# A change to a kernel

A Trainium2 kernel in raw Bass. Each change is traced through the code before it is run; then its result is given, and at the end why.

## The inputs

From the reference program:

~~~python
D_MODEL = 1024
BATCH = 1
SEQ = 256
DEPTH = 2
N_EVEN = (DEPTH + 1) // 2
N_ODD = DEPTH // 2
NORM_EPS = 1e-6
D_FF = 2816
CONV_WIDTH = D_MODEL // 2
CONV_GROUPS = 8
CONV_TAPS = 3
RWKV_WIDTH = D_MODEL - CONV_WIDTH
RWKV_HEAD = 64
RWKV_HEADS = RWKV_WIDTH // RWKV_HEAD
DECAY_RANK = 32
ICLR_RANK = 32
GATE_RANK = 96
RWKV_GN_EPS = 64e-5
RWKV_SHIFT_COLS = 3 * RWKV_WIDTH + DECAY_RANK + ICLR_RANK + GATE_RANK
EVEN_IN = 3 * CONV_WIDTH + RWKV_SHIFT_COLS
_RWKV_SPLITS = (RWKV_WIDTH, 2 * RWKV_WIDTH, 3 * RWKV_WIDTH,
                3 * RWKV_WIDTH + DECAY_RANK, 3 * RWKV_WIDTH + DECAY_RANK + ICLR_RANK)
MLA_HEADS = 8
Q_RANK = 384
KV_RANK = 256
NOPE_DIM = 128
ROPE_DIM = 64
V_DIM = 128
QK_DIM = NOPE_DIM + ROPE_DIM
ODD_IN = Q_RANK + KV_RANK + ROPE_DIM
ROPE_THETA = 10000.0
Q_BLOCK = 128
ATTN_SCALE = QK_DIM ** -0.5
DEPTH_2 = 1
CHUNK = 64
D_CONV = 512
CONV_WIDTH_2 = 31
N_HEADS = 8
HEAD_DIM = 64
D_ATTN = N_HEADS * HEAD_DIM
D_MIX = D_CONV + D_ATTN
EPS = 1e-6
def setup_inputs(seed=0):
    out = dict(first_inputs(seed))
    for name, value in second_inputs(seed + 1).items():
        if name != "x":
            out[name + "_2"] = value
    return out
def setup_inputs(seed=0):
    import zlib
    import numpy as np
    out = dict(_drawn_inputs(seed))
    spreads = {}
    factors = {'rwkv_w_up': 3.009,
     'rwkv_k_k': 4.663,
     'rwkv_k_a': 7.826,
     'rwkv_ln_w': 8.0,
     'rwkv_ln_b': 5.745,
     'mla_q_a_norm': 8.0,
     'mla_kv_a_norm': 8.0,
     'mla_q_norm': 8.0,
     'mla_k_norm': 8.0,
     'ffn1_norm_2': 3.399,
     'conv_b_2': 3.432,
     'conv_ln_b_2': 7.648,
     'out_norm_conv_2': 12.328,
     'ffn2_norm_2': 4.72,
     'mix_norm_2': 3.93,
     'conv_ln_g_2': 4.027,
     'out_norm_attn_2': 8.0}
    for name, (base, spread) in spreads.items():
        noise = np.random.default_rng([zlib.crc32(name.encode()), seed]).standard_normal(out[name].shape)
        drawn = base * np.exp(spread * noise) if base else spread * noise
        out[name] = __import__('jax').numpy.asarray(drawn.astype(out[name].dtype))
    for name, factor in factors.items():
        out[name] = (out[name] * factor).astype(out[name].dtype)
    return out
~~~

## The kernel

This version passes the check below. Parts that the changes do not touch are left out, as marked.

~~~python
from contextlib import ExitStack
import numpy as np
import concourse.bass as bass
from concourse import mybir
F32 = mybir.dt.float32
F32R = mybir.dt.float32r
I32 = mybir.dt.int32
ALU = mybir.AluOpType
ACT = mybir.ActivationFunctionType
X = mybir.AxisListType.X
P = 128
T = 256
D = 1024
KD = D // P
# ... lines 15 to 26 left out
LOG_W = float(np.exp(-0.5))
# ... lines 28 to 42 left out
    def done(self, instruction, name):
        self.finished += 1
        assert self.value[name] == self.finished, (name, self.value[name], self.finished)
        instruction.then_inc(self.sem, 1)
LEVELS = (2, 4, 8, 16, 32)
CONST_COLS = {}
# ... lines 49 to 84 left out
PARAM_COLS = {}
# ... lines 86 to 123 left out
def blocks(w, cols=P):
# ... lines 125 to 129 left out
def weight_units(a):
# ... lines 131 to 141 left out
    def ffn(gate, up, down):
# ... lines 143 to 199 left out
def build(nc, units_gu, units_dn, x_in, positions, constants, params, low_rank, final_gain, out, stages=STAGES):
    first_pair, n_units = [], 0
# ... lines 202 to 205 left out
    with ExitStack() as ctx:
# ... lines 207 to 215 left out
        h_hi, h_lo = sb("h_hi", [P, KD, T], F32R), sb("h_lo", [P, KD, T], F32R)
        silu = sb("silu", [P, 2, T])
# ... lines 218 to 232 left out
        banks = ctx.enter_context(nc.psum_tensor("banks", [P, 8, 512], F32))
        def const(name, n=P):
            return cst[0:n, CONST_COLS[name]]
        def pcol(name, i=0, n=P, at=0):
            c = PARAM_COLS[name].start + i
            return par[at:at + n, c:c + 1]
# ... lines 239 to 263 left out
        def landed(eng, sems, pair, p):
            eng.wait_ge(sems[p], 16 * (pair + 1))
# ... lines 266 to 268 left out
        def hi_gu(act, pair, p):
            landed(act, gu_landed, pair, p)
            count(act, gu_used, 2 * pair + p - 1)
            nc.scalar.copy(gu_hi[:, p, :], raw_gu[:, p, :]).then_inc(gu_hi_ready, 1)
        def hi_dn(act, pair, p, n=DN):
# ... lines 274 to 276 left out
        def lo_gu(dve, pair, p):
            dve.wait_ge(gu_hi_ready, 2 * pair + p + 1)
            nc.vector.tensor_tensor(gu_lo[:, p, :], raw_gu[:, p, :], gu_hi[:, p, :].bitcast(F32),
                                    ALU.subtract).then_inc(gu_lo_ready, 1)
        def lo_dn(dve, pair, p, n=DN):
            dve.wait_ge(dn_hi_ready, 2 * pair + p + 1)
            count(dve, dn_lo_ready, 2 * pair + p)
            nc.vector.tensor_tensor(dn_lo[:, p, 0:n], raw_dn[:, p, 0:n], dn_hi[:, p, 0:n].bitcast(F32),
                                    ALU.subtract).then_inc(dn_lo_ready, 1)
        def lo_dn_pool(pool, pair, p, n=DN):
            pool.wait_ge(dn_hi_ready, 2 * pair + p + 1)
            count(pool, dn_lo_ready, 2 * pair + p)
            nc.gpsimd.tensor_tensor(dn_lo[:, p, 0:n], raw_dn[:, p, 0:n], dn_hi[:, p, 0:n].bitcast(F32),
                                    ALU.subtract).then_inc(dn_lo_ready, 1)
# ... lines 291 to 301 left out
        def h_hi_act(act, s):
            for b in range(4):
                act.wait_ge(xT_ready, 4 * s + b + 1)
                for i in range(2):
                    k = 2 * b + i
                    ins = nc.scalar.activation(h_hi[:, k, :], banks[:, first_bank(s) + b, i * T:(i + 1) * T], ACT.Copy,
                                               scale=pcol("norms", s * KD + k))
# ... lines 309 to 313 left out
        def squares_act(act, s, t, loaded=False):
            if t == 0 and not loaded:
                nc.scalar.preload_act_table_set("natural_log_exp_and_others")
            if s == 0:
                act.wait_ge(x_loaded[t], 16)
            else:
                act.wait_ge(x_ready, 4 * s - 2 + 2 * t)
            nc.scalar.activation(xn[:, t, :], x[:, t, :], ACT.Square,
                                 accum_out=sumsq[:, t:t + 1]).then_inc(squares_ready, 1)
        def inverse_root_act(act, s):
# ... lines 324 to 327 left out
            nc.scalar.activation(rstd[:, :], rstd[:, :], ACT.Exp, scale=-0.5).then_inc(rstd_ready, 1)
# ... lines 329 to 366 left out
        def add_to_x(dve, s):
            if s + 1 < len(stages) and stages[s] != "ffn":
                lo_gu(dve, first_pair[s + 1], 0)
            if stages[s] == "ffn":
                dve.wait_ge(half_ready, ffn_index(s) + 1)
            elif stages[s] == "fox":
                wait(dve, FX, "act", "rs_conv")
                wait(dve, FX, "dve", ("attn", 3))
            scale = rstd_half if stages[s] == "ffn" else FST["rs_conv"] if stages[s] == "fox" else None
            for t in range(2):
                for c in range(2):
                    if 2 * t + c < 3:
                        dve.wait_ge(quarters_summed, 3 * s + 2 * t + c + 1)
                    else:
                        dve.wait_ge(gu_used if stages[s] == "even" else dn_used, last_unit[s])
                    nc.vector.scalar_tensor_tensor(
                        out=x[:, t, c * 512:(c + 1) * 512], in0=banks[:, (0 if stages[s] == "mla" else 4) + 2 * t + c, :],
                        scalar=1.0 if scale is None else scale[:, t:t + 1],
                        in1=x[:, t, c * 512:(c + 1) * 512], op0=ALU.mult, op1=ALU.add).then_inc(x_ready, 1)
        def ffn_act(act, pair, p, f, ahead):
            hi_dn(act, pair, p)
            act.wait_ge(gate_ready, f + 1)
            nc.scalar.activation(silu[:, p, :], silu[:, p, :], ACT.Silu).then_inc(silu_ready, 1)
            act.wait_ge(act_ready, f + 1)
            nc.scalar.copy(act_hi[:, p, :], act32[:, p, :]).then_inc(act_hi_ready, 1)
            if ahead:
                hi_gu(act, pair + 1, p)
        def ffn_dve(dve, pair, p, f, ahead):
            dve.wait_ge(gu_used, 2 * pair + p + 1)
            nc.vector.tensor_tensor(silu[:, p, :], banks[:, p, 0:T], rstd_row, ALU.mult).then_inc(gate_ready, 1)
            dve.wait_ge(silu_ready, f + 1)
            nc.vector.tensor_tensor(act32[:, p, :], silu[:, p, :], banks[:, p, T:2 * T],
                                    ALU.mult).then_inc(act_ready, 1)
            dve.wait_ge(act_hi_ready, f + 1)
            nc.vector.tensor_tensor(act_lo[:, p, :], act32[:, p, :], act_hi[:, p, :].bitcast(F32),
                                    ALU.subtract).then_inc(act_lo_ready, 1)
            if ahead:
                lo_gu(dve, pair + 1, p)
        def ffn_up(pe, pair, p, f, norm=None):
            if norm == 0:
                pe.wait_ge(first_gate, 2)
            else:
                pe.wait_ge(gu_lo_ready, 2 * pair + p + 1)
            count(pe, act_ready, f - 1)
            for side in range(2):
                if norm == 0 and side == 1:
                    pe.wait_ge(gu_lo_ready, 1)
                for k in range(KD):
                    if norm is not None and side == 0 and k % 2 == 0:
                        pe.wait_ge(h_lo_ready, 4 * norm + k // 2 + 1)
                    w = slice((side * KD + k) * P, (side * KD + k + 1) * P)
                    ins = three_products(banks[:, p, side * T:(side + 1) * T],
                                         (gu_hi[:, p, w], gu_lo[:, p, w]), (h_hi[:, k, :], h_lo[:, k, :]),
                                         k == 0, k == KD - 1)
            ins.then_inc(gu_used, 1)
        def ffn_down(pe, pair, p, f, first, last):
            pe.wait_ge(dn_lo_ready, 2 * pair + p + 1)
            pe.wait_ge(act_lo_ready, f + 1)
            for t in range(2):
                tok = slice(t * P, (t + 1) * P)
                for c in range(2):
                    w = slice(c * 512, (c + 1) * 512)
# ... lines 429 to 433 left out
        def ffn_number(s):
            return FFN_UNITS * sum(k == "ffn" for k in stages[:s])
        HALF = FFN_UNITS // 2
        def ffn_all_act(act, s):
            b, f = first_pair[s], ffn_number(s)
            if s == 0:
                h_hi_act(act, s)
                landed(act, gu_landed, 0, 0)
                nc.scalar.copy(gu_hi[:, 0, UP_HALF], raw_gu[:, 0, UP_HALF]).then_inc(gu_hi_ready, 1)
                hi_gu(act, 0, 1)
                for t in range(2):
                    squares_act(act, s, t)
# ... lines 446 to 454 stand in the diff
                for p in range(early, 2):
                    hi_gu(act, b, p)
            nc.scalar.preload_act_table(ACT.Silu)
            rstd_row_act(act, s)
# ... lines 459 to 467 left out
            ffn_act(act, b + i, 0, f + 2 * i, s + 1 < len(stages))
            ffn_act(act, b + i, 1, f + 2 * i + 1, False)
        def ffn_all_dve(dve, s):
            b, f = first_pair[s], ffn_number(s)
            if s == 0:
# ... lines 473 to 475 left out
                nc.vector.tensor_tensor(gu_lo[:, 0, GATE_HALF], raw_gu[:, 0, GATE_HALF], gu_hi[:, 0, GATE_HALF].bitcast(F32),
                                        ALU.subtract).then_inc(first_gate, 1)
            h_lo_dve(dve, s)
            if s > 0 and stages[s - 1] in ("ffn", "mla", "fox"):
                lo_gu(dve, b, 1)
                rstd_row_dve(dve, s)
            else:
                if s == 0:
                    dve.wait_ge(gu_hi_ready, 1)
                    nc.vector.tensor_tensor(gu_lo[:, 0, UP_HALF], raw_gu[:, 0, UP_HALF], gu_hi[:, 0, UP_HALF].bitcast(F32),
                                            ALU.subtract).then_inc(gu_lo_ready, 1)
# ... lines 487 to 501 left out
            ffn_dve(dve, b + i, 0, f + 2 * i, s + 1 < len(stages))
            ffn_dve(dve, b + i, 1, f + 2 * i + 1, False)
            add_to_x(dve, s)
        def ffn_all_pool(pool, s):
            b = first_pair[s]
# ... lines 507 to 511 left out
        def ffn_all_pe(pe, s):
            b, f = first_pair[s], ffn_number(s)
# ... lines 514 to 524 left out
        def unit(s, u):
            return first_pair[s] + u // 2, u % 2
        def split_act(act, s, u, n=DN):
            if 2 * first_pair[s] + u + 1 < last_unit[s]:
                hi_gu(act, *unit(s, u + 1))
# ... lines 530 to 534 left out
        def gu_weights(pe, s, u):
            pair, p = unit(s, u)
            pe.wait_ge(gu_lo_ready, 2 * pair + p + 1)
            return lambda a, n: (gu_hi[:, p, a:a + n], gu_lo[:, p, a:a + n])
        def dn_weights(pe, s, u):
            pair, p = unit(s, u)
            pe.wait_ge(dn_lo_ready, 2 * pair + p + 1)
# ... lines 542 to 546 left out
        def part_used(eng, s, u, part):
            eng.wait_ge((gu_used, dn_used)[part], 2 * first_pair[s] + u + 1)
# ... lines 549 to 557 left out
        D_AT = ((7, 0), (2, 0), (7, 256))
# ... lines 559 to 612 left out
        def rows64(g):
            return slice(64 * g, 64 * g + 64)
# ... lines 615 to 649 left out
        def even_act(act, s):
# ... lines 651 to 654 left out
            def evac(i):
                after(act, "pe", ("tile", i))
                if i < MIXED:
                    m = 96 if i in LOW_TILES else P
                    ins = nc.scalar.activation(tile_target(i), tile_place(i), ACT.Copy,
                                               scale=omu[0:m, mix_column(i):mix_column(i) + 1])
# ... lines 661 to 689 left out
            nc.scalar.activation(rstd[:, 1:2], rstd[:, 1:2], ACT.Exp, scale=-0.5).then_inc(rstd_ready, 1)
# ... lines 691 to 731 left out
            for name, slot, i, sign in (("e0", E0, 1, -1.0), ("em", EM, 0, 1.0), ("e1", E1, 0, -1.0)):
                done(nc.scalar.activation(c4(slot).rearrange("p j (m t) -> p j m t", m=2), sums[:, i], ACT.Exp,
                                          scale=sign * LOG_W), name)
# ... lines 735 to 817 left out
        def even_dve(dve, s):
            done = EV["dve"].done
            tt, ts, stt = nc.vector.tensor_tensor, nc.vector.tensor_scalar, nc.vector.scalar_tensor_tensor
# ... lines 821 to 823 left out
            cols = lambda name, n: par[:, PARAM_COLS[name].start:PARAM_COLS[name].start + n]
# ... lines 825 to 1029 left out
        def even_pe(pe, s):
            done = EV["pe"].done
            mm = nc.tensor.matmul
# ... lines 1033 to 1186 left out
            for n in range(3):
                m, c = divmod(n, 2)
                for j in range(4):
                    for g in range(2):
                        bank, at = D_AT[n]
# ... lines 1192 to 1262 left out
        def wait(eng, S, who, name):
            eng.wait_ge(S[who].sem, S[who].value[name])
# ... lines 1265 to 1338 left out
            def done(ins, name):
                MS["pool"].done(ins, name)
                pool.wait_ge(MS["pool"].sem, MS["pool"].finished)
# ... lines 1342 to 1430 left out
        def mla_act(act, s):
# ... lines 1432 to 1456 left out
            def hi_c(blocks, bank, at, gain):
                for i, j in enumerate(blocks):
                    ins = nc.scalar.activation(h_hi[:, j, :], banks[:, bank, (at + i) * T:(at + i + 1) * T], ACT.Copy,
                                               scale=gain[i])
# ... lines 1461 to 1480 left out
            def value(g, t):
                mla_there(act, s, ("v", g, t))
                done(nc.scalar.activation(v_mla[:, t, g * 512:(g + 1) * 512], banks[:, 6 + t, :], ACT.Copy,
                                          scale=MST["sig_kv"][:, t:t + 1]), ("v", g, t))
# ... lines 1485 to 1493 left out
            def queries(g, t):
                mla_there(act, s, ("q", g, t))
                wait(act, MS, "dve", ("ss_k", g, t))
                for i in range(2):
                    bank = 4 * g + 2 * t + i
# ... lines 1499 to 1510 left out
            def exponentials(g, i):
                wait(act, MS, "dve", ("shift", g, i))
                for hh in (2 * i, 2 * i + 1):
                    for b, cols in enumerate(BLOCKS_Q):
                        ins = nc.scalar.activation(probs[g][:, hh, cols], banks[:, 4 * g + hh, cols], ACT.Exp,
                                                   bias=softmax_cols(g, "shift")[:, hh, b:b + 1],
                                                   scale=of_heads["rs_q"][:, g, b, hh:hh + 1],
# ... lines 1518 to 1575 left out
        def mla_dve(dve, s):
            tt, ts, stt = nc.vector.tensor_tensor, nc.vector.tensor_scalar, nc.vector.scalar_tensor_tensor
# ... lines 1578 to 1703 left out
        def mla_pe(pe, s):
            done = MS["pe"].done
            mm = nc.tensor.matmul
            tokens = lambda t: slice(t * P, (t + 1) * P)
# ... lines 1708 to 1825 left out
            def attend(g):
                for i in range(2):
                    wait(pe, MS, "dve", ("probs", g, i))
                    for hh in (2 * i, 2 * i + 1):
                        for c in range(3):
                            ins = nc.tensor.transpose(banks[:, 4 * g + hh, c * P:(c + 1) * P],
                                                      probs[g][:, hh, c * P:(c + 1) * P], ident)
                    done(ins, ("probsT", g, i))
                for i in range(2):
                    wait(pe, MS, "act", ("probsT", g, i))
                    for hh in (2 * i, 2 * i + 1):
                        h = 4 * g + hh
                        o = banks[:, 4 * g + 2 * i, hh % 2 * T:(hh % 2 + 1) * T]
                        pt = probsT[g][:, hh, :]
                        mm(o, v_mla[:, 0, h * P:(h + 1) * P], pt[:, 0:T], start=True, stop=False)
                        ins = mm(o[:, P:T], v_mla[:, 1, h * P:(h + 1) * P], pt[:, T:3 * P], start=False, stop=True)
# ... lines 1842 to 1864 left out
        MIX["mla"] = {"pe": mla_pe, "act": mla_act, "dve": mla_dve, "pool": mla_pool, "early": mla_early_pool}
# ... lines 1866 to 1875 left out
        u_pad, acc, k_ch, q_ch, sq_o = (by_block(Fx[n]) for n in ("u_pad", "acc", "kT", "qT", "sq"))
# ... lines 1877 to 1882 left out
        fox_mask, select_r = (act_hi[:, :, :].rearrange("p a t -> p (a t)")[:, c] for c in (slice(0, 3 * P), slice(3 * P, 3 * P + 8)))
        fox_ident, c_rows = (act_lo[:, :, :].rearrange("p a t -> p (a t)")[:, c] for c in (slice(0, P), slice(P, 4 * P)))
        at, FST = 0, {}
        for name, n in (("rstd8", 2), ("z", 16), ("low", 16), ("soft", 16), ("bn", 12), ("mv", 4), ("rs_var", 2), ("rs_attn", 2),
# ... lines 1887 to 1894 left out
        def fox_names():
            halves = lambda name, g: [(name, g, 0), (name, g, 1)]
            pe = [("ag", 0), ("uT", 0), "fT", ("kT", 0), ("kT", 1), "cum", "q", ("qT", 0), ("qT", 1)]
            pe += halves("scores", 0) + [("uT", 1)] + halves("scores", 1)
            pe += halves("probsT", 0) + halves("probsT", 1) + [("o", 0), ("o", 1)]
            pe += [("accT", 0), ("accT", 1), "ss_attn", ("yT", 0), ("yT", 1), "attn_rows", "ss_conv"]
            act = ["rstd8", ("sig", 0), ("uT", 0), "diag", "k", "f", "exp_f", "ln_f", ("kT", 0), ("kT", 1), "c_hi", "q", ("qT", 0),
# ... lines 1902 to 1908 stand in the diff
            score = lambda g, i: [("max", g, i), ("shift", g, i)]
            dve = [("u", 0)] + taps(0, 0, A[3]) + ["z", "nabs", "low"] + taps(0, A[3], A[4]) + ["logf"] + taps(0, A[4], A[5])
# ... lines 1911 to 1917 stand in the diff
            return {"pe": pe, "act": act, "dve": dve, "pool": pool}
        FX = stage_steps("fox", fox_names())
        fox_consts, fox_mask_ready = sem("fox_consts"), sem("fox_mask_ready")
        def fox_there(eng, s, name):
            ends = {"k": (2, 0), "f": (2, 1), ("ag", 1): (5, 0), "v": (6, 1)}
# ... lines 1923 to 1933 left out
        def fox_pool(pool, s):
            pool.wait_ge(fox_consts, 16)
            pool.wait_ge(x_ready, 4 * s)
            nc.gpsimd.tensor_copy(select_r, select)
            nc.gpsimd.tensor_copy(fox_ident, ident)
            nc.gpsimd.tensor_scalar(fox_mask, const("causal"), -1.0e30, None, ALU.max).then_inc(fox_mask_ready, 1)
        def fox_act(act, s):
            done = FX["act"].done
            cp = nc.scalar.copy
            hi_gu(act, *unit(s, 1))
            hi_dn(act, *unit(s, 0))
            nc.scalar.preload_act_table_set("natural_log_exp_and_others")
            h_hi_act(act, s)
            for t in range(2):
                squares_act(act, s, t, loaded=True)
            inverse_root_act(act, s)
            act.wait_ge(rstd_ready, rstds_before(s) + 2)
            done(nc.scalar.activation(FST["rstd8"], rstd[:, :], ACT.Copy, scale=FOX_SCALE), "rstd8")
            hi_dn(act, *unit(s, 1))
            hi_gu(act, *unit(s, 2))
            hi_dn(act, *unit(s, 2), 64)
            def sigmoids(i):
                fox_there(act, s, ("ag", i))
                for t in range(2):
                    ins = nc.scalar.activation(sig[:, t, i * T:(i + 1) * T], banks[:, 4 + 2 * i + t, T:2 * T], ACT.Sigmoid,
                                               scale=rstd[:, t:t + 1])
# ... lines 1960 to 1963 left out
            def tokens_scaled(name, dst, bank, scale):
                fox_there(act, s, name)
                for t in range(2):
                    ins = nc.scalar.activation(dst[:, t, :], banks[:, bank + t, :], ACT.Copy, scale=scale[:, t:t + 1])
                done(ins, name)
            def turned(name, dst, bank):
                for b in range(2):
                    wait(act, FX, "pe", (name, b))
                    done(cp(dst[:, 2 * b:2 * b + 2, :].rearrange("p j t -> p (j t)"), banks[:, bank + b, :]), (name, b))
            def exponentials(g, i):
                wait(act, FX, "dve", ("shift", g, i))
                for hh in (2 * i, 2 * i + 1):
                    for b, cols in enumerate(BLOCKS_Q):
                        ins = nc.scalar.activation(f_probs[g][:, hh, cols], banks[:, hh, cols], ACT.Exp,
                                                   bias=softmax_cols(g, "shift")[:, hh, b:b + 1],
                                                   accum_out=softmax_cols(g, "sum")[:, hh, b:b + 1])
                done(ins, ("exp", g, i))
            def normalized(g, i):
                wait(act, FX, "dve", ("recip", g, i))
                for hh in (2 * i, 2 * i + 1):
                    for b, cols in enumerate(BLOCKS_Q):
                        part = f_probs[g][:, hh, cols]
                        ins = nc.scalar.activation(part, part, ACT.Copy, scale=softmax_cols(g, "max")[:, hh, b:b + 1])
                done(ins, ("probs", g, i))
            def turned_probs(g, i):
                wait(act, FX, "pe", ("probsT", g, i))
                b = probs_bank(g, i)
                done(cp(f_probsT[g][:, 2 * i:2 * i + 2, :], banks[:, b:b + 2, 0:3 * P]), ("probsT", g, i))
            def outputs(g):
# ... lines 1993 to 2002 stand in the diff
                done(nc.scalar.activation(dst, dst, ACT.Exp, scale=-0.5), "rs_" + name)
            sigmoids(0)
            wait(act, FX, "pool", "pads")
            u_turned(0)
            hi_gu(act, *unit(s, 3))
            hi_dn(act, *unit(s, 3))
            for n in range(2 * PE_TAPS):
                tap, j = OWN_TAPS + n // 2, 2 + n % 2
                ins = nc.scalar.activation(tap_diag[:, n, :], ident, ACT.Copy, scale=pcol("long_w", 4 * tap + j))
            done(ins, "diag")
            tokens_scaled("k", k_tok, 6, rstd)
            hi_gu(act, *unit(s, 4))
# ... lines 2015 to 2021 left out
            hi_gu(act, *unit(s, 5))
            turned("kT", k_ch, 0)
            wait(act, FX, "pe", "cum")
            for at, n in ((0, P), (P, 2 * P)):
                ins = nc.scalar.activation(c_rows[:, at:at + n], banks[:, 2, 256:256 + n], ACT.Copy, scale=-1.0)
# ... lines 2027 to 2029 left out
            hi_gu(act, *unit(s, 6))
            turned("qT", q_ch, 2)
# ... lines 2032 to 2038 left out
            hi_gu(act, *unit(s, 7))
            u_turned(1)
            hi_dn(act, *unit(s, 7))
            nc.scalar.preload_act_table_set("natural_log_exp_and_others")
# ... lines 2043 to 2046 left out
            normalized(1, 1)
            turned_probs(0, 1)
            hi_gu(act, *unit(s, 8))
            tokens_scaled("v", v_fox, 4, rstd)
            turned_probs(1, 0)
# ... lines 2052 to 2057 stand in the diff
            column_roots("var", mean_var[:, :, 1], FST["rs_var"], 1.0)
            wait(act, FX, "pe", "ss_attn")
            column_roots("attn", banks[:, 7, 0:2], FST["rs_attn"], 1.0 / RW)
            hi_dn(act, *unit(s, 9))
            for b in range(2):
                wait(act, FX, "pe", ("yT", b))
                for i in range(2):
                    j = 2 * b + i
                    ins = nc.scalar.activation(z_ch[:, j, :], banks[:, 6 + b, i * T:(i + 1) * T], ACT.Silu,
                                               scale=pcol("cln_g", j), bias=pcol("cln_b", j))
            done(ins, "silu")
            wait(act, FX, "act", "silu")
# ... lines 2070 to 2075 stand in the diff
            tt, ts, stt = nc.vector.tensor_tensor, nc.vector.tensor_scalar, nc.vector.scalar_tensor_tensor
            done = FX["dve"].done
            h_lo_dve(dve, s)
            lo_dn(dve, *unit(s, 0))
            lo_gu(dve, *unit(s, 1))
            lo_dn(dve, *unit(s, 1))
            lo_gu(dve, *unit(s, 2))
            def gated(i):
                wait(dve, FX, "act", ("sig", i))
                for t in range(2):
                    ins = stt(out=u_tok[:, t, i * T:(i + 1) * T], in0=banks[:, 4 + 2 * i + t, 0:T], scalar=rstd[:, t:t + 1],
                              in1=sig[:, t, i * T:(i + 1) * T], op0=ALU.mult, op1=ALU.mult)
                done(ins, ("u", i))
            def taps(i, first, last):
                for tap in range(first, last):
                    for j in (2 * i, 2 * i + 1):
                        w, src = pcol("long_w", 4 * tap + j), u_pad[:, j, tap:tap + T]
                        if tap == 0:
                            ins = ts(acc[:, j, :], src, w, pcol("long_b", j), ALU.mult, ALU.add)
                        else:
                            wait(dve, FX, "dve", ("tap", tap - 1, j))
                            ins = stt(out=acc[:, j, :], in0=src, scalar=w, in1=acc[:, j, :], op0=ALU.mult, op1=ALU.add)
                        done(ins, ("tap", tap, j))
            def shifts(g, i):
                wait(dve, FX, "pe", ("scores", g, i))
                heads = slice(2 * i, 2 * i + 2)
                for b, cols in enumerate(BLOCKS_Q):
                    ins = nc.vector.reduce_max(softmax_cols(g, "max")[:, heads, b:b + 1],
                                               banks[:, 2 * i:2 * i + 2, cols], X)
                done(ins, ("max", g, i))
                wait(dve, FX, "dve", ("max", g, i))
                done(ts(softmax_cols(g, "shift")[:, heads, :], softmax_cols(g, "max")[:, heads, :], -1.0, None, ALU.mult),
                     ("shift", g, i))
            def reciprocals(g, i):
                wait(dve, FX, "act", ("exp", g, i))
                heads = slice(2 * i, 2 * i + 2)
# ... lines 2112 to 2123 stand in the diff
            wait(dve, FX, "act", ("uT", 0))
            taps(0, 0, A[0])
            lo_gu(dve, *unit(s, 3))
            taps(0, A[0], A[1])
            lo_dn(dve, *unit(s, 3))
            taps(0, A[1], A[2])
            lo_gu(dve, *unit(s, 4))
            taps(0, A[2], A[3])
            wait(dve, FX, "pe", "fT")
            eight = lambda ap, t: ap[:, 8 * t:8 * t + 8]
            for t in range(2):
                ins = stt(out=eight(FST["z"], t), in0=banks[:, 3, 8 * t:8 * t + 8], scalar=rstd[:, t:t + 1],
# ... lines 2136 to 2138 left out
            done(stt(out=FST["soft"], in0=FST["z"], scalar=-1.0, in1=FST["z"], op0=ALU.mult, op1=ALU.min), "nabs")
            done(ts(FST["low"], FST["z"], 0.0, None, ALU.min), "low")
            lo_dn(dve, *unit(s, 4))
            taps(0, A[3], A[4])
            wait(dve, FX, "act", "ln_f")
            twice = lambda ap: ap.rearrange("p (t i c) -> p t i c", t=2, i=1).to_broadcast([P, 2, 2, 8])
            wait(dve, FX, "pool", "pads")
            wait(dve, FX, "dve", "low")
            done(tt(logf.rearrange("p t (i c) -> p t i c", c=8)[:, :, 0:5:4, :], twice(FST["low"]), twice(FST["soft"]),
                    ALU.subtract), "logf")
            lo_gu(dve, *unit(s, 5))
            taps(0, A[4], A[5])
            wait(dve, FX, "act", "c_hi")
            for at, n in ((0, P), (P, 2 * P)):
                ins = stt(out=c_rows[32:40, at:at + n], in0=banks[32:40, 2, 256:256 + n], scalar=-1.0,
                          in1=c_rows[32:40, at:at + n].bitcast(F32), op0=ALU.mult, op1=ALU.subtract)
            done(ins, "c_lo")
            lo_dn(dve, *unit(s, 5))
            taps(0, A[5], A[6])
            lo_gu(dve, *unit(s, 6))
            shifts(0, 0)
            taps(0, A[6], A[7])
            shifts(0, 1)
            taps(0, A[7], A[8])
# ... lines 2163 to 2165 left out
            taps(0, A[8], A[9])
            gated(1)
            taps(0, A[9], A[10])
            wait(dve, FX, "act", ("uT", 1))
            taps(1, 0, B[0])
            shifts(1, 0)
            taps(1, B[0], B[1])
# ... lines 2173 to 2177 left out
            taps(1, B[1], B[2])
            outputs(0)
            taps(1, B[2], B[3])
            outputs(1)
            lo_gu(dve, *unit(s, 8))
            taps(1, B[3], B[4])
# ... lines 2184 to 2189 left out
            wait(dve, FX, "act", "rs_var")
            for t in range(2):
                done(ts(y_tok[:, t, :], banks[:, 4 + t, :], mean_var[:, t, 0:1], FST["rs_var"][:, t:t + 1],
                        ALU.subtract, ALU.mult), ("yn", t))
            lo_dn(dve, *unit(s, 8))
            lo_gu(dve, *unit(s, 9))
            for j in range(4):
                wait(dve, FX, "act", ("hi_conv", j))
                done(stt(out=h_lo[:, j, :], in0=z_ch[:, j, :], scalar=pcol("out_conv", j), in1=h_hi[:, j, :].bitcast(F32),
                         op0=ALU.mult, op1=ALU.subtract), ("lo_conv", j))
            lo_dn(dve, *unit(s, 9))
            wait(dve, FX, "act", "rs_attn")
            wait(dve, FX, "pe", "attn_rows")
            for t in range(2):
                for c in range(2):
                    half = x[:, t, c * 512:(c + 1) * 512]
                    done(stt(out=half, in0=banks[:, 2 * t + c, :], scalar=FST["rs_attn"][:, t:t + 1], in1=half,
                             op0=ALU.mult, op1=ALU.add), ("attn", 2 * t + c))
            add_to_x(dve, s)
        def fox_pe(pe, s):
            done = FX["pe"].done
            mm = nc.tensor.matmul
            tokens = lambda t: slice(t * P, (t + 1) * P)
            gained_pe(pe, s)
            def block(k, t):
                return h_hi[:, k, tokens(t)], h_lo[:, k, tokens(t)]
            def project(bank, ks, w, base, n=512):
                for i, k in enumerate(ks):
                    for t in range(2):
                        ins = three_products(banks[:, bank + t, 0:n], block(k, t), w(base + i * n, n), k == 0, k == KD - 1)
# ... lines 2220 to 2224 left out
            def turn(bank, at, source):
                for t in range(2):
                    ins = nc.tensor.transpose(banks[:, bank, at + t * P:at + (t + 1) * P], source[:, t], ident)
                return ins
            def turn_u(i):
                wait(pe, FX, "dve", ("u", i))
                for jj in range(2):
                    ins = turn(6 * i, jj * T, u_tok[:, :, i * T + jj * P:i * T + (jj + 1) * P])
                done(ins, ("uT", i))
            def turn_heads(name, source, bank):
                wait(pe, FX, "act", name[0])
                for b in range(2):
                    for jj in range(2):
                        ins = turn(bank + b, jj * T, source[:, :, (2 * b + jj) * P:(2 * b + jj + 1) * P])
# ... lines 2239 to 2256 left out
            for t in range(2):
                ins = nc.tensor.transpose(banks[:, 3, 8 * t:8 * t + 8], f_rows[:, tokens(t)], ident[0:HEADS, 0:HEADS])
# ... lines 2259 to 2265 left out
            mm(banks[:, 2, 256:512], logf[:, 0, :], upto, start=True, stop=False)
            done(mm(banks[:, 2, 256 + P:512], logf[:, 1, :], upto[:, 0:P], start=False, stop=True), "cum")
# ... lines 2268 to 2270 left out
            wait(pe, FX, "dve", "c_lo")
            turn_heads("qT", q_tok, 2)
            project(6, (2, 3), dn(4), 0).then_inc(dn_used, 1)
            def scores(g):
# ... lines 2275 to 2289 stand in the diff
                for hh in range(2):
                    for c in range(3):
                        ins = nc.tensor.transpose(banks[:, probs_bank(g, i) + hh, c * P:(c + 1) * P],
                                                  f_probs[g][:, 2 * i + hh, c * P:(c + 1) * P], ident)
                done(ins, ("probsT", g, i))
            def attend(g):
                wait(pe, FX, "act", ("probsT", g, 1))
                for i in range(2):
                    for hh in (2 * i, 2 * i + 1):
                        h = 4 * g + hh
                        o = banks[rows64(h % 2), 6 + g, i * T:(i + 1) * T]
                        pt = f_probsT[g][:, hh, :]
                        mm(o, v_fox[:, 0, h * 64:(h + 1) * 64], pt[:, 0:T], start=True, stop=False)
                        ins = mm(o[:, P:T], v_fox[:, 1, h * 64:(h + 1) * 64], pt[:, T:3 * P], start=False, stop=True)
                done(ins, ("o", g))
            def out_row(first_bank_, k, w, base, first, last):
                for t in range(2):
                    for c in range(2):
# ... lines 2308 to 2312 left out
            def column_sums(bank, source, name):
                for t in range(2):
                    for j in range(4):
                        ins = mm(banks[:, bank, t:t + 1], source[:, j, tokens(t)], const("ones")[:, 0:1], start=j == 0,
# ... lines 2317 to 2333 left out
            turn_probs(1, 0)
            turn_probs(1, 1)
            wait(pe, FX, "act", "v")
            attend(0)
            attend(1)
# ... lines 2339 to 2344 stand in the diff
            for t in range(2):
                for j in range(2):
                    nc.tensor.transpose(banks[:, 4 + t, j * P:(j + 1) * P], acc[:, j, tokens(t)], ident)
                for n in range(2 * PE_TAPS):
                    tap, j = OWN_TAPS + n // 2, 2 + n % 2
                    mm(banks[:, 4 + t, j * P:(j + 1) * P], u_pad[:, j, tap + t * P:tap + (t + 1) * P], tap_diag[:, n, :],
                       start=n == 0, stop=False)
            wait(pe, FX, "dve", ("tap", OWN_TAPS - 1, 3))
            for t in range(2):
# ... lines 2354 to 2361 stand in the diff
            wait(pe, FX, "dve", ("yn", 1))
            for b in range(2):
                for jj in range(2):
                    ins = turn(6 + b, jj * T, y_tok[:, :, (2 * b + jj) * P:(2 * b + jj + 1) * P])
                done(ins, ("yT", b))
# ... lines 2367 to 2378 left out
        MIX["fox"] = {"pe": fox_pe, "act": fox_act, "dve": fox_dve, "pool": fox_pool, "early": fox_early_pool}
        block = ctx.enter_context(nc.Block())
        @block.sync
        def _(sp):
            for t in range(2):
                sp.dma_start(x[:, t, :], x_in[:, t, :]).then_inc(x_loaded[t], 16)
            def load(pair, p):
                count(sp, gu_lo_ready, 2 * pair + p - 1)
                sp.dma_start(raw_gu[:, p, :], units_gu[bass.ds(2 * pair + p, 1), :, :].rearrange("a p n -> p (a n)")
                             ).then_inc(gu_landed[p], 16)
                count(sp, dn_lo_ready, 2 * pair + p - 1)
                sp.dma_start(raw_dn[:, p, :], units_dn[bass.ds(2 * pair + p, 1), :, :].rearrange("a p n -> p (a n)")
# ... lines 2391 to 2395 left out
            rest = slice(CONST_COLS["ones"].stop, CONSTS)
            sp.dma_start(cst[:, rest], constants[:, rest]).then_inc(consts_loaded, 16)
            sp.dma_start(lora[:, :, :], low_rank).then_inc(consts_loaded, 16)
            with sp.Fori(1, n_units // 2) as pair:
                load(pair, 0)
                load(pair, 1)
            sp.wait_ge(x_ready, 4 * len(stages) - 4)
            sp.dma_start(gain_row, final_gain.to_broadcast([P, D])).then_inc(gain_loaded, 16)
            sp.wait_ge(x_ready, 4 * len(stages) + 2)
# ... lines 2405 to 2407 left out
        def _(pool):
# ... lines 2409 to 2411 left out
            for s, kind in enumerate(stages):
                if kind == "ffn":
                    if s + 1 < len(stages) and "early" in MIX.get(stages[s + 1], {}):
                        pool.wait_ge(consts_loaded, 32)
                        MIX[stages[s + 1]]["early"](pool, s + 1)
# ... lines 2417 to 2421 left out
        def _(act):
            early = slice(0, CONST_COLS["ones"].stop)
            act.dma_start(cst[:, early], constants[:, early]).then_inc(ident_loaded, 16)
            act.dma_start(par[:, :], params).then_inc(params_loaded, 16)
            nc.scalar.preload_act_table_set("natural_log_exp_and_others")
            act.wait_ge(params_loaded, 16)
            act.wait_ge(eps_ready, 3)
            for s, kind in enumerate(stages):
                if kind == "ffn":
# ... lines 2431 to 2433 left out
            rstd_of(act, len(stages))
# ... lines 2435 to 2486 left out
~~~

## The check

Each version is built for the chip and then run in the instruction-level simulator with its race detector on. The run must end, and the outputs must be finite and agree with the reference within bounds. A version can fail by a data race, a semaphore race, a deadlock, NaN or inf, wrong values, a read of memory that it has not written, or a refusal by the build. The simulator fills memory that was never written with NaN and refuses most reads of bytes that still belong to an earlier tile. The race detector takes semaphore waits and drains, with what follows from them, as order. Queue order serves between TensorE's matmuls and transposes, except in the row-tile case below; on another engine it does not order a compute instruction's write after an earlier compute instruction's read, whatever the distance. It also counts as data races, when nothing orders them, two engines on one PSUM bank and 32-partition quadrant, reads included; two matmuls from different row tiles of one tiling mode into one bank and quadrant; and two Pool instructions in which different Q7 cores both read or both write the same 16 partitions, the cores being counted from each operand's start partition. A wait on an engine's compute instruction covers its earlier compute instructions. Most reads of SBUF or PSUM bytes last written under another tensor's name are refused, padding included.

## Change 1, to the kernel above

~~~diff
--- before.py
+++ after.py
@@ -446,9 +446,9 @@
                 inverse_root_act(act, s)
             else:
                 early = 2 if stages[s - 1] != "even" else 1
-                for p in range(stages[s - 1] == "ffn", early):
+                for p in range(stages[s - 1] in ("ffn", "fox"), early):
                     hi_gu(act, b, p)
-                squares_act(act, s, 0)
+                squares_act(act, s, 0, loaded=stages[s - 1] == "fox")
                 h_hi_act(act, s)
                 squares_act(act, s, 1)
                 inverse_root_act(act, s)
@@ -1902,7 +1902,7 @@
                    ("qT", 1)]
             act += halves("exp", 0) + halves("probs", 0) + [("sig", 1), ("uT", 1)] + halves("exp", 1)
             act += [("probsT", 0, 0)] + halves("probs", 1) + [("probsT", 0, 1), "v"] + halves("probsT", 1)
-            act += [("o", 0), ("o", 1), "ln_var", "rs_var", "ln_attn", "rs_attn", "silu"]
+            act += [("hi_attn", j) for j in range(4)] + ["sq_attn", "ln_var", "rs_var", "ln_attn", "rs_attn", "silu"]
             act += [("hi_conv", j) for j in range(4)] + ["sq_conv", "ln_conv", "rs_conv"]
             taps = lambda i, a, b: [("tap", tap, j) for tap in range(a, b) for j in (2 * i, 2 * i + 1)]
             A, B = TAP_SPLIT
@@ -1911,7 +1911,8 @@
             dve += ["c_lo"] + taps(0, A[5], A[6]) + score(0, 0) + taps(0, A[6], A[7]) + score(0, 1) + taps(0, A[7], A[8])
             dve += halves("recip", 0) + taps(0, A[8], A[9]) + [("u", 1)] + taps(0, A[9], A[10])
             dve += taps(1, 0, B[0]) + score(1, 0) + taps(1, B[0], B[1]) + score(1, 1) + halves("recip", 1)
-            dve += taps(1, B[1], B[2]) + [("lo_attn", 0)] + taps(1, B[2], B[3]) + [("lo_attn", 1)] + taps(1, B[3], B[4])
+            dve += taps(1, B[1], B[2]) + [("lo_attn", 0), ("lo_attn", 1)] + taps(1, B[2], B[3])
+            dve += [("lo_attn", 2), ("lo_attn", 3)] + taps(1, B[3], B[4])
             dve += [("bn", 0), ("bn", 1), ("mv", 0), ("mv", 1), ("yn", 0), ("yn", 1)]
             dve += [("lo_conv", j) for j in range(4)] + [("attn", b) for b in range(4)]
             pool = ["pads"]
@@ -1993,10 +1994,8 @@
                 wait(act, FX, "pe", ("o", g))
                 for jj in range(2):
                     j = 2 * g + jj
-                    nc.scalar.activation(h_hi[:, 4 + j, :], banks[:, 6 + g, jj * T:(jj + 1) * T], ACT.Copy,
-                                         scale=pcol("out_attn", j))
-                done(nc.scalar.activation(sq_o[:, 2 * g:2 * g + 2, :].rearrange("p j t -> p (j t)"), banks[:, 6 + g, :],
-                                          ACT.Square), ("o", g))
+                    done(nc.scalar.activation(h_hi[:, 4 + j, :], banks[:, 6 + g, jj * T:(jj + 1) * T], ACT.Copy,
+                                              scale=pcol("out_attn", j)), ("hi_attn", j))
             def column_roots(name, src, dst, scale):
                 done(nc.scalar.activation(dst, src, ACT.Ln, scale=scale, bias=eps_col[:, 0:1]), "ln_" + name)
                 wait(act, FX, "act", "ln_" + name)
@@ -2052,6 +2051,7 @@
             turned_probs(1, 1)
             outputs(0)
             outputs(1)
+            done(nc.scalar.activation(sq_o.rearrange("p (g j) t -> p g (j t)", g=2), banks[:, 6:8, :], ACT.Square), "sq_attn")
             hi_dn(act, *unit(s, 8))
             hi_gu(act, *unit(s, 9))
             wait(act, FX, "dve", ("mv", 1))
@@ -2070,6 +2070,8 @@
             for j in range(4):
                 done(nc.scalar.activation(h_hi[:, j, :], z_ch[:, j, :], ACT.Copy, scale=pcol("out_conv", j)), ("hi_conv", j))
             done(nc.scalar.activation(sq_z, z_ch, ACT.Square), "sq_conv")
+            nc.scalar.preload_act_table_set("natural_log_exp_and_others")
+            hi_gu(act, first_pair[s + 1], 0)
             wait(act, FX, "pe", "ss_conv")
             column_roots("conv", banks[:, 0, 0:2], FST["rs_conv"], 1.0 / RW)
         def fox_dve(dve, s):
@@ -2112,12 +2114,11 @@
                 done(nc.vector.reciprocal(softmax_cols(g, "max")[:, heads, :], softmax_cols(g, "sum")[:, heads, :]),
                      ("recip", g, i))
             def outputs(g):
-                wait(dve, FX, "act", ("o", g))
                 for jj in range(2):
                     j = 2 * g + jj
-                    ins = stt(out=h_lo[:, 4 + j, :], in0=banks[:, 6 + g, jj * T:(jj + 1) * T], scalar=pcol("out_attn", j),
-                              in1=h_hi[:, 4 + j, :].bitcast(F32), op0=ALU.mult, op1=ALU.subtract)
-                done(ins, ("lo_attn", g))
+                    wait(dve, FX, "act", ("hi_attn", j))
+                    done(stt(out=h_lo[:, 4 + j, :], in0=banks[:, 6 + g, jj * T:(jj + 1) * T], scalar=pcol("out_attn", j),
+                             in1=h_hi[:, 4 + j, :].bitcast(F32), op0=ALU.mult, op1=ALU.subtract), ("lo_attn", j))
             A, B = TAP_SPLIT
             gated(0)
             lo_dn(dve, *unit(s, 2), 64)
@@ -2275,15 +2276,16 @@
                 for i in range(2):
                     if g:
                         wait(pe, FX, "act", ("exp", 0, i))
-                    for hh in (2 * i, 2 * i + 1):
+                    pair = (2 * i, 2 * i + 1)
+                    for hh in pair:
                         h = 4 * g + hh
-                        r, j = rows64(h % 2), h // 2
-                        bank = banks[:, hh, :]
-                        mm(bank[:, 0:3 * P], select_r[:, h:h + 1].to_broadcast([P, P]), c_rows[:, :],
+                        mm(banks[:, hh, 0:3 * P], select_r[:, h:h + 1].to_broadcast([P, P]), c_rows[:, :],
                            start=True, stop=False)
-                        mm(bank[:, 0:3 * P], fox_ident, fox_mask, start=False, stop=False)
-                        mm(bank[:, 0:P], q_ch[r, j, tokens(0)], k_ch[r, j, tokens(0)], start=False, stop=False)
-                        ins = mm(bank[:, P:3 * P], q_ch[r, j, tokens(1)], k_ch[r, j, :], start=False, stop=True)
+                        mm(banks[:, hh, 0:3 * P], fox_ident, fox_mask, start=False, stop=False)
+                    for q, keys, cols in ((0, slice(0, P), slice(0, P)), (1, slice(0, T), slice(P, 3 * P))):
+                        for hh in pair:
+                            r, j = rows64(hh % 2), 2 * g + i
+                            ins = mm(banks[:, hh, cols], q_ch[r, j, tokens(q)], k_ch[r, j, keys], start=False, stop=q == 1)
                     done(ins, ("scores", g, i))
             def turn_probs(g, i):
                 wait(pe, FX, "act", ("probs", g, i))
@@ -2339,6 +2341,7 @@
             wait(pe, FX, "dve", ("lo_attn", 0))
             w = gu(7)
             out_row(0, 4, w, 0, True, False)
+            wait(pe, FX, "dve", ("lo_attn", 1))
             out_row(0, 5, w, D, False, False).then_inc(gu_used, 1)
             wait(pe, FX, "act", "diag")
             wait(pe, FX, "dve", ("tap", LONG_TAPS - 1, 1))
@@ -2354,8 +2357,9 @@
                 for j in (2, 3):
                     ins = mm(banks[:, 4 + t, j * P:(j + 1) * P], acc[:, j, tokens(t)], ident, start=False, stop=j == 3)
                 done(ins, ("accT", t))
-            wait(pe, FX, "dve", ("lo_attn", 1))
+            wait(pe, FX, "dve", ("lo_attn", 3))
             out_row(0, 6, dn(7), 0, False, False).then_inc(dn_used, 1)
+            wait(pe, FX, "act", "sq_attn")
             column_sums(7, sq_o, "ss_attn")
             w = gu(8)
             wait(pe, FX, "act", "rs_attn")
~~~

### Trace

1. The hunks, in order.
- 446: the "ffn" stage after "fox" skips `hi_gu(act, b, 0)` and the table preload in `squares_act`.
- 1902: ACT names `("o", 0)`, `("o", 1)` become `("hi_attn", 0..3)` and `"sq_attn"`.
- 1911: DVE names `("lo_attn", g)` become `("lo_attn", 0..3)`.
- 1993: ACT `outputs(g)` signals after each copy of bank 6+g into `h_hi[:, 4 + j]`; its Square leaves.
- 2052: one Square of `banks[:, 6:8, :]` into `sq_o`, after `outputs(1)`.
- 2070: a preload and `hi_gu(act, first_pair[s + 1], 0)` after `"sq_conv"`; touches `gu_hi[:, 0]`, `gu_landed[0]`, `gu_used`, `gu_hi_ready`.
- 2112: DVE `outputs(g)` waits on `("hi_attn", j)` before each read of bank 6+g.
- 2275: `scores` reorders its matmuls over banks `hh` = 0..3.
- 2339: TensorE waits on `("lo_attn", 1)` before `out_row(0, 5, ...)`.
- 2354: TensorE waits on `("lo_attn", 3)`, then on `"sq_attn"` before `column_sums(7, sq_o, ...)`.

2. Names against calls. `done` asserts `self.value[name] == self.finished`. ACT issues `hi_attn` 0, 1 in `outputs(0)`, 2, 3 in `outputs(1)`, then `"sq_attn"`, then `"ln_var"` in `column_roots("var", ...)`, as listed. DVE issues `taps(1, B[1], B[2])`, `lo_attn` 0, 1, `taps(1, B[2], B[3])`, `lo_attn` 2, 3, `taps(1, B[3], B[4])`, as listed. The printed counts agree. The waits of the last "ffn"-side code on removed names cannot be found in the printed lines; `("o", g)` is still waited on only under `"pe"`, where it remains.

3. Operands of the new Square. `sq_o[:, 2 * g:2 * g + 2, :]` flattened to 512 columns in the old line, so `sq_o` is [128, 4, 256]. The rearrange gives [128, 2, 512], which matches `banks[:, 6:8, :]`. The Trainium skill, "Advanced Engine Details and Errata", states that trn2 lets one instruction read several PSUM banks. Block j = 2g + jj receives bank 6+g, columns jj·256 onward, as before. ACT has waited on `("o", 0)` and `("o", 1)` in the two `outputs` calls, so both banks are complete. The reader `column_sums(7, sq_o, "ss_attn")` now follows `wait(pe, FX, "act", "sq_attn")`, which also puts its write to bank 7 after the Square.

4. Bank 6, ACT against DVE. Let v be ACT's count at `("hi_attn", 0)`. ACT's sequence:
- v: copy of bank 6, columns 0:256
- v+1: copy of bank 6, columns 256:512
- v+2: copy of bank 7, columns 0:256
- v+3: copy of bank 7, columns 256:512
- v+4: Square of banks 6 and 7

In the passing version DVE ran `wait(dve, FX, "act", ("o", g))` once, and that signal sat on the Square, ACT's last read of bank 6+g in that phase. Both DVE reads came after all three ACT reads. That wait is removed.
Now j = 0: `wait(dve, FX, "act", ("hi_attn", j))` asks for v only, then `stt` reads `banks[:, 6, 0:256]` on 128 partitions. Is ACT's instruction v+1, which reads `banks[:, 6, 256:512]` on 128 partitions, ordered with that read? DVE's wait covers v and earlier. In the other direction, the ACT loop body holds only the activation and `done`; the single wait, `wait(act, FX, "pe", ("o", g))`, stands before the loop.

5. Could an earlier DVE wait already cover v+1? The printed DVE code before `outputs(0)` is `taps(1, B[1], B[2])`, which waits only on DVE's own taps. Lines 2173 to 2177 are left out. The name list places `score(1, 1)` and `halves("recip", 1)` there, and ACT's `normalized(1, 1)` waits on `("recip", 1, 1)` before it reaches `outputs`, so a DVE wait ahead of those steps cannot be on v+1. Could TensorE's `("o", 0)` carry `("lo_attn", 0)` to ACT? `("lo_attn", 0)` follows `("hi_attn", 0)`, which follows `("o", 0)`, so it cannot. The DVE read for j = 0 and the ACT read v+1 are unordered, on bank 6, all four quadrants. The Trainium skill, "PSUM — Partial Sum Buffer", states that a ScalarE read against a VectorE read on one bank and quadrant collides, even at disjoint columns. The check counts that pair as a data race.

6. The remaining trips. j = 1 waits for v+1 and reads bank 6; the Square at v+4 reads bank 6 as well, and no ACT wait on DVE stands between `outputs(1)` and that line. j = 2 waits for v+2 and reads bank 7 beside v+3 and v+4. j = 3 waits for v+3 and reads bank 7 beside v+4. Every trip has an unordered ACT partner. The `h_hi[:, 4 + j]` operand itself is covered by each wait.

7. `scores`. For `hh` in (2i, 2i+1), the old `j = h // 2` with h = 4g + hh is 2g + i, and `h % 2` is `hh % 2`: g = 0, i = 0 gives j = 0; g = 1, i = 1 gives j = 3. Bank `hh` still gets `start=True` first, the mask, columns 0:128, then columns 128:384 with `stop`. Rows 0:64 write even banks and rows 64:128 odd banks, so two row tiles of that mode never share a bank. The signal is on the last matmul, and the Trainium skill, "PSUM — Partial Sum Buffer", states that matmuls start and complete in program order. This hunk holds.

8. TensorE waits. `out_row(0, 4)` follows `lo_attn` 0 and `out_row(0, 5)` follows `lo_attn` 1. `out_row(0, 6)` follows `lo_attn` 3, which covers 2 and DVE's last read of bank 7 before `column_sums` writes there. ACT reaches `"sq_attn"` with waits only on `("o", 0)` and `("o", 1)`, so the new wait forms no cycle.

9. The moved `hi_gu`. `range(True, 2)` yields p = 1 only; p = 0 is now issued in `fox_act`, after `hi_gu(act, *unit(s, 9))`, so `gu_hi_ready` counts in the same order. With b = `first_pair[s + 1]`, it waits for `gu_landed[0]` at 16(b + 1) and `gu_used` at 2b − 1. ACT issues it before `"rs_conv"`. Does either wait need `"rs_conv"`? The load waits on `gu_lo_ready` at 2b − 1 and on the earlier loads' `dn_lo_ready` counts, which DVE raises before `add_to_x`. Where TensorE raises `gu_used` to 2b − 1 lies in lines 2367 to 2378, left out. The reader `lo_gu(dve, first_pair[s + 1], 0)` in `add_to_x` waits on `gu_hi_ready` at 2b + 1, raised by this copy.

10. Tables. The new preload precedes `column_roots("conv", ...)`, and no printed ACT function from another set stands between it and `squares_act(act, s, 0, loaded=True)`.

11. Weighing. The unordered ACT and DVE reads of banks 6 and 7 in steps 5 and 6 exist on every schedule, since they come from missing waits and not from timing. The first is `("lo_attn", 0)` against `("hi_attn", 1)` on bank 6. The open point of step 9 comes later in the stage and is only possible. The forecast is a data race by PSUM bank conflict.

Verdict before the run: it fails with a data race (chance of passing: 4 in 100).

### Result

The version failed with a data race.

~~~text
PsumBankConflict: PSUM bank conflict (core 0): DVE READ(banks) and the earlier Activation READ(banks) both use PSUM bank 6, partitions 0-31, and nothing orders them: the earlier instruction is Activation instruction #842 and engine DVE is only synchronized with Activation instructions through #841.
Prior Instruction I-1530 : ACT Activation out=[dt.float32r@h_hi_set+1280:[[2048, 128], [1, 256]]] in=[dt.float32@banks_set+3328:[[4096, 128], [1, 256]], 0, dt.float32@par_set+398:[[409, 128], [1, 1]], 0] func=ActivationFunctionType.Copy  update:S[fox_act_steps]++1
Current Instruction I-2893 : DVE TensorScalarPtr wait:S[fox_act_steps]>=30 out=[dt.float32r@h_lo_set+1024:[[2048, 128], [1, 256]]] in=[dt.float32@banks_set+3072:[[4096, 128], [1, 256]], dt.float32@par_set+397:[[409, 128], [1, 1]], dt.float32@h_hi_set+1024:[[2048, 128], [1, 256]]] op0=AluOpType.mult reverse0=False op1=AluOpType.subtract reverse1=False apply_transpose=False is_tensor_scalar_addr=False is_scalar_tensor_tensor=True is_tensor_tensor_scan=False negate_second_output=False  update:S[fox_dve_steps]++1
~~~

## Trying a fix

Steps 4 to 6 found this fault. DVE I-2893 is the j = 0 `stt`; its count of 30 stops at Activation #841, while #842 (I-1530) is the copy for `("hi_attn", 1)`, also reading bank 6. A repair must order both copies before DVE, and DVE before the Square.

~~~diff
--- before.py
+++ after.py
@@ -2052,4 +2052,5 @@
             outputs(0)
             outputs(1)
+            wait(act, FX, "dve", ("lo_attn", 3))
             done(nc.scalar.activation(sq_o.rearrange("p (g j) t -> p g (j t)", g=2), banks[:, 6:8, :], ACT.Square), "sq_attn")
             hi_dn(act, *unit(s, 8))
@@ -2117,5 +2118,5 @@
                 for jj in range(2):
                     j = 2 * g + jj
-                    wait(dve, FX, "act", ("hi_attn", j))
+                    wait(dve, FX, "act", ("hi_attn", 2 * g + 1))
                     done(stt(out=h_lo[:, 4 + j, :], in0=banks[:, 6 + g, jj * T:(jj + 1) * T], scalar=pcol("out_attn", j),
                              in1=h_hi[:, 4 + j, :].bitcast(F32), op0=ALU.mult, op1=ALU.subtract), ("lo_attn", j))
~~~

Each bank now passes from both ACT copies to both DVE reads, and the Square follows the last of those. No name or count moves. The new ACT wait adds a deadlock risk, but the printed DVE steps up to `("lo_attn", 3)` need only earlier ACT signals; the left-out lines 2173 to 2177 likely agree. The remaining risk is a second fault, perhaps in the moved `hi_gu`, whose `gu_used` count rests on left-out lines. A pass is likely. Chance of passing: 86 in 100.

The patched version passed the check.

The pass bears out the cure in the simulator; the patched version was not run on a chip. It gives up overlap: `("hi_attn", 0)` and `("hi_attn", 2)` release no DVE read, and the Square stands behind `("lo_attn", 3)`. "A repair must" is too strong: DVE may also read each bank after its Square, as before the change. "need only earlier ACT signals" is false: `wait(dve, FX, "pe", "fT")` is among those steps. Lines 2173 to 2177 were a guess; that the run ended settles the deadlock, not what those lines hold.

## Why change 1 failed

The rule is the one that step 5 rests on: two engines on one bank and quadrant collide, reads at disjoint columns included. The page named there reports status 1004 and mostly wrong data when such reads overlap, so a chip is exposed too (not run). Before the change, the wait on `("o", g)` held DVE until the Square that followed both copies.

The trace in hindsight. The forecast was right. Steps 4 and 5 decided it and named the reported pair. Step 5 rested partly on left-out DVE lines; the message settles them. Step 9 left the `gu_used` wait of the moved `hi_gu` open on left-out TensorE lines; the patched version keeps that call as it was and does not deadlock in the simulator. The later pairs of step 6 were not reached by the failing run; the patch orders them too.

To carry over. When one signal after a group of PSUM accesses is split into per-block signals so that a second engine starts earlier, list by bank and 32-partition quadrant, not by column, what the first engine still reads or writes after each signal. Where the second engine then touches the same bank and quadrant, the access needs another bank or quadrant, or a wait.
